# Window-attention phase: pool layout, K/V load schedule and unit order, with finer pacing of the gate and projection filler in both attention phases

A Trainium2 kernel in Tile, reviewed for correctness before it was run.

## The reference

~~~python
import jax, jax.numpy as jnp
from jax import lax
import numpy as np
D_MODEL = 1024
BATCH = 1
SEQ = 2048
DEPTH = 1
GRID_W = 64
HEAD_DIM = 64
A_HEADS = D_MODEL // (2 * HEAD_DIM)
A_KV_HEADS = A_HEADS // 4
A_WINDOW = 128
A_BLOCK = 128
B_HEADS = D_MODEL // (2 * HEAD_DIM)
B_KH_MAX = 8
B_KW = 16
D_FF = 4 * D_MODEL
EPS = 1e-6
A_WIDTH = A_HEADS * HEAD_DIM
A_KV_WIDTH = A_KV_HEADS * HEAD_DIM
B_WIDTH = B_HEADS * HEAD_DIM
IN_WIDTH = A_WIDTH + 2 * A_KV_WIDTH + 3 * B_WIDTH + 2 * D_MODEL
kernel_name = "hybrid_window_gqa_natten_gated_encoder"
def rms_norm(x, g):
    xf = x.astype(jnp.float32)
    var = jnp.mean(xf * xf, axis=-1, keepdims=True)
    return (xf * lax.rsqrt(var + EPS)).astype(x.dtype) * g
def alibi_slopes(n):
    return 2.0 ** (-8.0 * jnp.arange(1, n + 1, dtype=jnp.float32) / n)
def windowed_gqa(q, k, v, sink):
    b, s, _, d = q.shape
    nb = s // A_BLOCK
    grp = A_HEADS // A_KV_HEADS
    qb = q.reshape(b, nb, A_BLOCK, A_KV_HEADS, grp, d)
    pad = ((0, 0), (A_BLOCK, A_BLOCK), (0, 0), (0, 0))
    kp = jnp.pad(k, pad)
    vp = jnp.pad(v, pad)
    slopes = alibi_slopes(A_HEADS).reshape(A_KV_HEADS, grp)
    sink_f = sink.astype(jnp.float32).reshape(A_KV_HEADS, grp)
    scale = d ** -0.5
    def block(i):
        qi = qb[:, i]
        ki = lax.dynamic_slice_in_dim(kp, i * A_BLOCK, 3 * A_BLOCK, axis=1)
        vi = lax.dynamic_slice_in_dim(vp, i * A_BLOCK, 3 * A_BLOCK, axis=1)
        q_pos = i * A_BLOCK + jnp.arange(A_BLOCK)
        k_pos = (i - 1) * A_BLOCK + jnp.arange(3 * A_BLOCK)
        dist = jnp.abs(q_pos[:, None] - k_pos[None, :])
        valid = (dist <= A_WINDOW) & (k_pos[None, :] >= 0) & (k_pos[None, :] < s)
        sc = jnp.einsum('bqkgd,bskd->bkgqs', qi, ki).astype(jnp.float32) * scale
        sc = sc - slopes[:, :, None, None] * dist.astype(jnp.float32)
        sc = jnp.where(valid, sc, -jnp.inf)
        sink_col = jnp.broadcast_to(sink_f[None, :, :, None, None], sc.shape[:-1] + (1,))
        p = jax.nn.softmax(jnp.concatenate([sc, sink_col], axis=-1), axis=-1)[..., :-1]
        return jnp.einsum('bkgqs,bskd->bqkgd', p.astype(v.dtype), vi)
    out = lax.map(block, jnp.arange(nb))
    return jnp.moveaxis(out, 0, 1).reshape(b, s, A_WIDTH)
def neighborhood_attn(q, k, v, rpb):
    b, s, h, d = q.shape
    rows = s // GRID_W
    kh = min(B_KH_MAX, rows)
    qg = q.reshape(b, rows, GRID_W, h, d)
    kg = k.reshape(b, rows, GRID_W, h, d)
    vg = v.reshape(b, rows, GRID_W, h, d)
    cols = jnp.arange(GRID_W)
    col_start = jnp.clip(cols - B_KW // 2, 0, GRID_W - B_KW)
    col_idx = col_start[:, None] + jnp.arange(B_KW)[None, :]
    dc = col_idx - cols[:, None] + (B_KW - 1)
    rpb_f = rpb.astype(jnp.float32)
    scale = d ** -0.5
    def row(r):
        r0 = jnp.clip(r - kh // 2, 0, rows - kh)
        kr = lax.dynamic_slice_in_dim(kg, r0, kh, axis=1)
        vr = lax.dynamic_slice_in_dim(vg, r0, kh, axis=1)
        kn = kr[:, :, col_idx]
        vn = vr[:, :, col_idx]
        qr = lax.dynamic_index_in_dim(qg, r, axis=1, keepdims=False)
        sc = jnp.einsum('bchd,brckhd->bhcrk', qr, kn).astype(jnp.float32) * scale
        dr = r0 + jnp.arange(kh) - r + (B_KH_MAX - 1)
        bias = rpb_f[:, dr[:, None, None], dc[None, :, :]]
        sc = sc + jnp.transpose(bias, (0, 2, 1, 3))[None]
        p = jax.nn.softmax(sc.reshape(b, h, GRID_W, kh * B_KW), axis=-1)
        p = p.reshape(b, h, GRID_W, kh, B_KW).astype(v.dtype)
        return jnp.einsum('bhcrk,brckhd->bchd', p, vn)
    out = lax.map(row, jnp.arange(rows))
    return jnp.moveaxis(out, 0, 1).reshape(b, s, B_WIDTH)
def setup_inputs(seed: int = 0) -> dict:
    key = jax.random.key(seed)
    ks = jax.random.split(key, 14)
    f32 = jnp.float32
    def nrm(k, shape, scale):
        return jax.random.normal(k, shape, f32) * scale
    return {
        "x": nrm(ks[0], (BATCH, SEQ, D_MODEL), 1.0),
        "norm_mix": 1.0 + nrm(ks[1], (DEPTH, D_MODEL), 0.02),
        "w_in": nrm(ks[2], (DEPTH, D_MODEL, IN_WIDTH), D_MODEL ** -0.5),
        "b_gate": nrm(ks[3], (DEPTH, 2 * D_MODEL), 0.01),
        "sink": nrm(ks[4], (DEPTH, A_HEADS), 0.5),
        "rpb": nrm(ks[5], (DEPTH, B_HEADS, 2 * B_KH_MAX - 1, 2 * B_KW - 1), 0.1),
        "w_proj_a": nrm(ks[6], (DEPTH, A_WIDTH, D_MODEL), A_WIDTH ** -0.5),
        "w_proj_b": nrm(ks[7], (DEPTH, B_WIDTH, D_MODEL), B_WIDTH ** -0.5),
        "w_out": nrm(ks[8], (DEPTH, D_MODEL, D_MODEL), D_MODEL ** -0.5),
        "norm_mlp": 1.0 + nrm(ks[9], (DEPTH, D_MODEL), 0.02),
        "w_up": nrm(ks[10], (DEPTH, D_MODEL, D_FF), D_MODEL ** -0.5),
        "w_down": nrm(ks[11], (DEPTH, D_FF, D_MODEL), D_FF ** -0.5),
        "norm_final": 1.0 + nrm(ks[12], (D_MODEL,), 0.02),
    }
def reference(x, norm_mix, w_in, b_gate, sink, rpb, w_proj_a, w_proj_b, w_out,
              norm_mlp, w_up, w_down, norm_final):
    b, s, _ = x.shape
    sizes = [A_WIDTH, A_KV_WIDTH, A_KV_WIDTH, B_WIDTH, B_WIDTH, B_WIDTH, D_MODEL, D_MODEL]
    offsets = [int(o) for o in np.cumsum(sizes)[:-1]]
    for l in range(DEPTH):
        h = rms_norm(x, norm_mix[l])
        z = h @ w_in[l]
        q_a, k_a, v_a, q_b, k_b, v_b, g_a, g_b = jnp.split(z, offsets, axis=-1)
        y_a = windowed_gqa(q_a.reshape(b, s, A_HEADS, HEAD_DIM),
                           k_a.reshape(b, s, A_KV_HEADS, HEAD_DIM),
                           v_a.reshape(b, s, A_KV_HEADS, HEAD_DIM), sink[l])
        y_b = neighborhood_attn(q_b.reshape(b, s, B_HEADS, HEAD_DIM),
                                k_b.reshape(b, s, B_HEADS, HEAD_DIM),
                                v_b.reshape(b, s, B_HEADS, HEAD_DIM), rpb[l])
        gates = jax.nn.sigmoid((jnp.concatenate([g_a, g_b], axis=-1) + b_gate[l])
                               .astype(jnp.float32)).astype(x.dtype)
        merged = (gates[..., :D_MODEL] * (y_a @ w_proj_a[l])
                  + gates[..., D_MODEL:] * (y_b @ w_proj_b[l]))
        x = x + merged @ w_out[l]
        h2 = rms_norm(x, norm_mlp[l])
        x = x + jnp.square(jax.nn.relu(h2 @ w_up[l])) @ w_down[l]
    return rms_norm(x, norm_final)
_drawn_inputs = setup_inputs
def setup_inputs(seed=0):
    import zlib
    import numpy as np
    out = dict(_drawn_inputs(seed))
    spreads = {}
    factors = {'norm_mix': 8.0,
     'b_gate': 39.19,
     'sink': 8.0,
     'rpb': 6.998,
     'norm_mlp': 9.203,
     'norm_final': 8.252}
    for name, (base, spread) in spreads.items():
        noise = np.random.default_rng([zlib.crc32(name.encode()), seed]).standard_normal(out[name].shape)
        drawn = base * np.exp(spread * noise) if base else spread * noise
        out[name] = __import__('jax').numpy.asarray(drawn.astype(out[name].dtype))
    for name, factor in factors.items():
        out[name] = (out[name] * factor).astype(out[name].dtype)
    return out
~~~

## The kernel before

This version passed the check below.

Parts that the change does not touch are left out, as marked.

~~~python
from contextlib import ExitStack, nullcontext
import concourse.bass as bass
import concourse.tile as tile
from concourse import mybir
from concourse.masks import make_identity
from concourse._compat import with_exitstack
F32 = mybir.dt.float32
F32R = mybir.dt.float32r
AF = mybir.ActivationFunctionType
ALU = mybir.AluOpType
PSUM = bass.MemoryType.PSUM
DRAM = bass.MemoryType.DRAM
D = 1024
S = 2048
HD = 64
AH = 8
BH = 8
FF = 4096
EPS = 1e-6
P = 128
KC = D // P
NB = 4
BT = 512
ROWS = 32
GW = 64
NEG = -1.0e30
O_QA, O_KA, O_VA, O_QB, O_KB, O_VB, O_GA, O_GB = 0, 512, 640, 768, 1280, 1792, 2304, 3328
B_R0 = [0, 4, 12, 20]
B_NR = [12, 16, 16, 12]
B_C0 = [0, 8, 24, 40]
B_W = [24, 32, 32, 24]
B_USE = [(0, 1), (0, 2), (0, 2), (1, 2), (1, 2), (2, 2), (2, 2), (3, 1)]
T_ROWS = 26
T_RO = 12
T_COFF = [8, 8, 8, 15]
T_W = [24, 32, 32, 24]
JT = [0, 1, 1, 2]
IT = [0, 1, 1, 2]
# ... lines 39 to 74 left out
def encoder_layer(ctx, tc, x, norm_mix, w_in, b_gate, sink, rpb, w_pa, w_pb, w_out,
                  norm_mlp, w_up, w_down, norm_final, dist_a, mask_b, out):
    nc = tc.nc
    V, A, G, PE, SY = nc.vector, nc.scalar, nc.gpsimd, nc.tensor, nc.sync
    def pool(name, side=None, space=None, stack=None):
        kw = {"reuse_waits": "tile"} if space is not DRAM else {}
        if side:
            kw["side"] = side
        if space:
            kw["space"] = space
        return (stack or ctx).enter_context(tc.tile_pool(name=name, bufs=1, **kw))
    def pools(stack, side, tags, name):
        return {t: pool(f"{name}_{t}", side=side, stack=stack) for t in tags}
    cp = pool("cp", side="left")
# ... lines 89 to 92 left out
    def psum(tag, bufs):
        n_ps[0] += 1
        return pps[tag].tile([P, 512], F32, tag=tag, bufs=bufs, name=f"{tag}_{n_ps[0]}")
    n_t = [0]
    def T(pl, shape, dt, tag, bufs):
        n_t[0] += 1
        pl = pl[tag] if isinstance(pl, dict) else pl
        return pl.tile(shape, dt, tag=tag, bufs=bufs, name=f"{tag}_{n_t[0]}")
    ident = cp.tile([P, P], F32, name="ident")
    make_identity(nc, ident)
    g_mix = cp.tile([P, KC], F32, name="g_mix")
    bg = cp.tile([P, 24], F32, name="bg")
    sink_t = cp.tile([P, AH], F32, name="sink_t")
    power = cr.tile([P, 1], F32, name="power")
    G.memset(power, -0.5)
    warm = cp.tile([P, 1], F32, name="warm")
# ... lines 109 to 115 left out
    qs_a = [[dp.tile([P, 4, 8, P], F32, name=f"qs_a{g}{m}") for m in range(2)] for g in range(2)]
    ks_a = [dp.tile([2, P, S // 2], F32, name=f"ks_a{m}") for m in range(2)]
    vs_a = [dp.tile([2, P, 8, P], F32, name=f"vs_a{m}") for m in range(2)]
    qs_b = [dp.tile([2, P, 4, 4, P], F32, name=f"qs_b{t}") for t in range(4)]
    ks_b = [dp.tile([2, P, S], F32, name=f"ks_b{t}") for t in range(4)]
    vs_b = [dp.tile([4 * GW, 4, 512], F32, name=f"vs_b{t}") for t in range(4)]
    h1d = [dp.tile([D, BT], F32, name=f"h1d{b}") for b in range(2)]
    zg = [[dp.tile([D, BT], F32, name=f"zg{b}{n}") for n in range(2)] for b in range(NB)]
    zp = [[dp.tile([P, BT], F32, name=f"zp{b}{f}") for f in range(8)] for b in range(NB)]
    h1s = {n: dp.tile([BT, BT], F32, name=f"h1sum{n}") for n in (5, 6, 7, 4)}
    y_a = [dp.tile([256, S], F32, name=f"y_a{g}") for g in range(2)]
    y_b = [dp.tile([P, S], F32, name=f"y_b{t}") for t in range(4)]
    x2d = [dp.tile([BT, D], F32, name=f"x2d{b}") for b in range(NB)]
    tabs = [dp.tile([BH, T_ROWS * w], F32, name=f"tab{n}") for n, w in enumerate((24, 32, 24))]
# ... lines 130 to 138 left out
    def slice_of(parts):
        return split_slice(load_slice(parts), V)
    def load_slice(parts):
        raw = T(wp, [P, KC, P], F32, "raw", 3)
        at = 0
# ... lines 144 to 146 left out
        return raw
    def split_slice(raw, eng=G):
        hl = T(wp, [P, 2, KC, P], F32R, "whl", 2)
        split_weights(raw, hl, eng)
        return hl
    def cols(w, c, n=P):
        return w[:, c : c + n]
    def mm3(ps, lh, ll, rh, rl, first, last):
        PE.matmul(ps, lh, rh, start=first, stop=False)
        PE.matmul(ps, lh, rl, start=False, stop=False)
        PE.matmul(ps, ll, rh, start=False, stop=last)
    def feature_tile(ps, hl, pages):
        hi, lo = pages
        for k in range(KC):
            mm3(ps, hl[:, 0, k, :], hl[:, 1, k, :], hi[k // 4][:, k % 4, :], lo[k // 4][:, k % 4, :],
                k == 0, k == KC - 1)
    last_dma = [None]
    def load_tile(pl, tag, bufs, rows):
        t = T(pl, [P, D], F32, tag, bufs)
        last_dma[0] = SY.dma_start(t, rows).ins
        return t
    def rstd_of(pl, t, jp=None, mean=False, small=False):
        st = T(pl, [P, 4], F32, "st", 4)
        junk = T(pl if jp is None else jp, [P, 512], mybir.dt.bfloat16 if small else F32, "junk", 1)
# ... lines 171 to 177 left out
        return r
    def normalised(pl, tiles, jp=None, by_scalar=False, small=False):
        for t in tiles:
            if by_scalar:
# ... lines 182 to 210 left out
    def split(src, hi, lo, eng):
        A.copy(hi, src)
        return eng.tensor_tensor(out=lo, in0=src, in1=hi.bitcast(F32), op=ALU.subtract).ins
    def mm3s(ps, lh, ll, rh, rl, first, last):
        PE.matmul(ps, lh, rh, start=first, stop=False, skip_group_check=True)
        PE.matmul(ps, lh, rl, start=False, stop=False, skip_group_check=True)
# ... lines 217 to 222 left out
    PAGE = [P, 4, BT]
# ... lines 224 to 231 left out
    def zbank(pl, bufs=1):
        n_ps[0] += 1
        return pl.tile([P, 512], F32, tag="b", bufs=bufs, name=f"zb_{n_ps[0]}")
# ... lines 235 to 248 left out
    class Junk(dict):
        def __missing__(self, tag):
            return self
        def tile(self, *a, **k):
            return in_e()[:, 0]
    def x_tiles(pl, b, bufs):
        out = []
        for t in range(4):
# ... lines 257 to 266 left out
    ORDER = (1, 2, 5, 6, 7, 4, 3)
# ... lines 268 to 340 left out
    def in_result(col, b, src, in_psum):
# ... lines 342 to 353 left out
        else:
# ... lines 355 to 357 left out
            A.dma_start(zg[b][f // 8][(f % 8) * P : (f % 8 + 1) * P, :], t)
    def half_tanh(out, z, f):
        A.activation(out, z, AF.Tanh, scale=0.5, bias=bg[:, f : f + 1])
    def in_quad(c, w, lf, right, ybanks=ypool, zbanks=zpool):
# ... lines 362 to 364 left out
        for n in ORDER:
            hl, (rh, rl) = next(lf), right[n]
            for a in range(na):
# ... lines 368 to 394 left out
                elif n == 3:
                    add(V, u2[a], ps, u2[a])
                    in_result(first, 1, u2[a], False)
            yield
    ORDER_3 = (1, 5, 6, 2, 7, 3, 4)
    def in_seeded(c, w, lf, right, b0=0):
        x, y, z = [None] * 2, [None] * 2, [None] * 2
        u2, c22 = [None] * 2, [None] * 2
        for n in ORDER_3:
            hl, (rh, rl) = next(lf), right[n]
            for a in range(w // P):
# ... lines 406 to 411 left out
                for k in range(4):
                    mm3s(ps, hl[:, 0, k, at], hl[:, 1, k, at], rh[:, k], rl[:, k], k == 0 and n in (1, 5), k == 3)
                first, second = c + a * P, c + w + a * P
                if n == 1:
# ... lines 416 to 423 left out
                elif n == 2:
                    in_result(first, b0, ps, True)
                elif n == 7:
                    add(V, c22[a], ps, c22[a])
                    in_result(second, b0 + 1, c22[a], False)
                elif n == 3:
                    add(V, u2[a], ps, u2[a])
                    in_result(first, b0 + 1, u2[a], False)
                elif n == 4:
                    in_result(second, b0, ps, True)
            yield
    def scaled(out, ps, k):
        A.activation(out, ps, AF.Copy, scale=g_mix[:, k : k + 1])
    def scaled_less(out, ps, k, t):
        V.scalar_tensor_tensor(out=out, in0=ps, scalar=g_mix[:, k : k + 1], in1=t, op0=ALU.mult, op1=ALU.subtract)
    gate_quads = [(O_GA + n * BT, 256) for n in range(4)]
    QUADS = [(O_KA, P), (O_QA, 256), (O_QB, 256), *gate_quads[:2], (O_KB, 256), (O_VB, 256), *gate_quads[2:]]
    SECOND = len(QUADS)
    QUADS += [(O_QA, 256), (O_QB, 256), (O_KB, 256), (O_VB, 256), (O_KA, P)]
    def row_half(c, w, p):
        t = in_raw()[:, :, 0 : 2 * w]
        SY.dma_start(t, w_in[0][p * BT : (p + 1) * BT, c : c + 2 * w].rearrange("(k p) f -> p k f", p=P))
        return t
    tiles = [x_tiles(xp, 0, 8), None]
    with nc.allow_non_contiguous_dma(reason="small per-feature vectors"):
        SY.dma_start(g_mix, norm_mix[0].rearrange("(k p) -> p k", p=P))
    ws0 = [kvw() for _ in range(2)]
    for p in range(2):
        SY.dma_start(ws0[p], w_in[0][p * BT : (p + 1) * BT, O_KA : O_KA + 256].rearrange("(k p) f -> p k f", p=P))
    ws1 = [row_half(*QUADS[1], 0)]
    tiles[1] = x_tiles(xp, 1, 8)
    ws1.append(row_half(*QUADS[1], 1))
    with tc.issue_after(last_dma[0]), nc.allow_non_contiguous_dma(reason="small per-feature vectors"):
        SY.dma_start(bg[:, 0:16], b_gate[0].rearrange("(k p) -> p k", p=P))
        SY.dma_start(sink_t, bcast(sink[0], AH))
    G.tensor_scalar(bg[:, 0:16], bg[:, 0:16], 0.5, 1.0, ALU.mult, ALU.mult)
    normalised(xp, tiles[0])
    right = {n: (in_page[n](), in_page[n]()) for n in (1, 2)}
    tbanks = [(tpool, 2), (zpool[0], 1), (tpool, 2), (zpool[1], 1), (ypool[0], 1), (ypool[1], 1)]
    for k in range(KC):
        ps = zbank(*tbanks[k % 6])
        turned(ps, tiles[0], k)
# ... lines 466 to 472 left out
    next(quad0)
    normalised(xp, tiles[1], by_scalar=True)
    next(quad1)
    next(quad1)
    ops2 = []
    def operands2():
        while True:
            yield ops2.pop(0)
    quad2 = in_quad(*QUADS[2], operands2(), right)
    for p in range(2):
        t = T(xp, [P, D], F32, "xin", 8).rearrange("p (k c) -> p k c", k=4)
        c = QUADS[2][0]
        SY.dma_start(t, w_in[0][p * BT : (p + 1) * BT, c : c + 256].rearrange("(k p) f -> p k f", p=P))
        ops2.append(left_parts(t, 256, V))
        if p == 0:
            with tc.issue_after(last_part[0]):
                for o, h, l in zip(halves(t1), *map(halves, right[1])):
                    add(V, o, h.bitcast(F32), l.bitcast(F32))
        next(quad2)
    for n in (5, 3, 6):
        right[n] = (in_page[n](), in_page[n]())
    def page_parts(n, t, eng):
        for s, h, l in zip(halves(t), *map(halves, right[n])):
            split(s, h, l, eng)
    for k in range(KC):
        ps = zbank(*tbanks[k % 6])
        turned(ps, tiles[1], k)
# ... lines 500 to 511 left out
    s_x.close()
    in_page.update({n: ring(s_z, f"zh{n}", PAGE, F32R, 2, "left") for n in (7, 4)})
    for n in (7, 4):
        right[n] = (in_page[n](), in_page[n]())
    next(quad0)
    next(quad1)
    page_parts(6, t1, V)
    for o, h, l in zip(halves(t1), *map(halves, right[2])):
        add(V, o, h.bitcast(F32), o, ALU.subtract)
        add(V, o, o, l.bitcast(F32))
# ... lines 522 to 530 left out
    s_kv.close()
    xp = {**pools(s_z, "right", ("xin",), "x2"), "st": cp}
    ws = in_weights(*QUADS[2])
    def bias_tables():
        rp = rpb[0]
        for n, (w, lo_rel) in enumerate(((24, -8), (32, -8), (24, -15))):
            tb = in_e()[0:BH].rearrange("h a b -> h (a b)")[:, 0 : T_ROWS * w]
            tb3 = tb.rearrange("h (r w) -> h r w", w=w)
            G.memset(tb, 0.0)
            ncol = min(w, 15 - lo_rel + 1)
            first = 15 + lo_rel
            SY.dma_start(tb3[:, T_RO - 7 : T_RO + 8, 0:ncol], rp[:, :, first : first + ncol])
            G.tensor_scalar(tb, tb, 8.0, 1.0, ALU.mult, ALU.mult)
            SY.dma_start(tabs[n], tb)
    wo_d = {n: dp.tile([2, 2, P, 2, BT], F32, name=f"wo_d{n}") for n in range(1, 8)}
# ... lines 546 to 585 left out
    def h1_page(n, src, p=None):
        pages = in_page[n](), in_page[n]()
        for half in range(2):
            t = own().rearrange("p (k c) -> p k c", k=2)
            SY.dma_start(t, src[half * 256 : (half + 1) * 256].rearrange("(k p) t -> p k t", p=P))
            h, l = (halves(page)[half] for page in pages)
            if p is None:
                split(t, h, l, V)
                continue
            for k in range(2):
                kk = 4 * p + 2 * half + k
                scaled(h[:, k], t[:, k], kk)
                scaled_less(l[:, k], t[:, k], kk, h[:, k].bitcast(F32))
        return pages
    def h1_right(out):
        for n in ORDER_3:
# ... lines 602 to 608 left out
    def in_turn(gens):
        for g in gens:
            yield from g
    right2 = {}
    for q in range(2, len(QUADS)):
        prep, steps, b0 = iter(()), 1, 0
        if q == 5:
# ... lines 616 to 620 left out
        elif q == SECOND - 1:
            prep = h1_right(right2)
        elif q == len(QUADS) - 1:
            prep = h1_last(right2)
        elif q >= SECOND:
# ... lines 626 to 633 left out
        lf = list(in_left(ws, QUADS[q][1], (1, 2) if q == 2 else (), ORDER if q == 2 else ORDER_3))
        if q + 1 < len(QUADS):
            ws = in_weights(*QUADS[q + 1])
        if q in (3, 4):
            xt = x_tiles(xp, q - 1, 3)
            normalised(xp, xt, Junk(), by_scalar=True)
        ops2.extend(lf if q == 2 else ())
        for n, _ in enumerate(quad2 if q == 2 else in_seeded(*QUADS[q], iter(lf), right, b0)):
            for _ in range(steps):
                next(prep, None)
            if q in (3, 4) and n < 4:
                turned_out(h1d[q - 3], in_e().rearrange("p k x -> p (k x)"), xt, n)
        for _ in prep:
            pass
    hp = {2: [[right2[n][z] for n in (1, 2)] for z in range(2)],
          3: [[right2[n][z] for n in ("b12", 3)] for z in range(2)]}
    s_z.close()
    s_zp.close()
    s_pp = ExitStack()
    pps.update({t: pool(f"pp_{t}", space=PSUM, stack=s_pp) for t in ("mm", "s", "pt", "av")})
    s_w = ExitStack()
    wp = pools(s_w, "right", ("raw", "whl", "z"), "w")
    s_a = ExitStack()
    ap_ = pools(s_a, "left", ("ka1", "va1", "qa", "sta", "sa", "ya", "dist", "ph", "pl"), "a")
    ap_.update(pools(s_a, "right", ("biasa0", "va0", "ka0", "biasa1"), "a"))
    dist = T(ap_, [P, 384], F32, "dist", 1)
    SY.dma_start(dist, dist_a)
    bias_a = [None] * 2
    def make_bias_a(g):
        t = T(ap_, [P, 4, 384], F32, f"biasa{g}", 1)
        for h in range(4):
            G.tensor_scalar(t[:, h], dist, 2.0 ** -(4 * g + h + 1), 1.0, ALU.mult, ALU.mult)
        bias_a[g] = t
    done, began = [], []
    kas = [T(ap_, [P, 2, S], F32R, f"ka{g}", 1) for g in range(2)]
    vas = [T(ap_, [P, 16, P], F32R, f"va{g}", 1) for g in range(2)]
    def load_kv(g, m):
        k, kd = kas[g][:, :, m * (S // 2) : (m + 1) * (S // 2)], ks_a[m][g]
        SY.dma_start(k[:, 0].bitcast(F32), kd)
        SY.dma_start(k[0:64, 1].bitcast(F32), kd[64:128])
        SY.dma_start(k[64:128, 1].bitcast(F32), kd[0:64])
        SY.dma_start(vas[g][:, 8 * m : 8 * m + 8].bitcast(F32), vs_a[m][g])
    def attn_a(g, i):
        c0, c1 = (1 if i == 0 else 0), (2 if i == 15 else 3)
        lo, hi = c0 * P, c1 * P
        n = hi - lo
        if bias_a[g] is None:
            make_bias_a(g)
        base = (i - 1) * P
        q = T(ap_, [P, 4, P], F32R, "qa", 3)
        began.append(SY.dma_start(q.bitcast(F32), qs_a[g][i // 8][:, :, i % 8]).ins)
        ka, v = kas[g], vas[g]
        s = T(ap_, [P, 4, 384], F32, "sa", 4)
        st = T(ap_, [P, 8, 4], F32, "sta", 8)
        mx, nm, sm, es, ri = (st[:, k, :] for k in range(5))
        for h in range(4):
            ps = psum("s", 3)
            PE.matmul(ps[:, :n], q[:, h, :], ka[:, 0, base + lo : base + hi], start=True, stop=False)
            PE.matmul(ps[:, :n], q[:, h, :], ka[:, 1, base + lo : base + hi], start=False, stop=True)
            V.tensor_tensor_reduce(out=s[:, h, lo:hi], in0=ps[:, :n], in1=bias_a[g][:, h, lo:hi], scale=1.0,
                                   scalar=sink_t[:, 4 * g + h : 4 * g + h + 1], op0=ALU.add, op1=ALU.max,
                                   accum_out=mx[:, h : h + 1])
        A.activation(nm, mx, AF.Copy, scale=-1.0)
        V.tensor_tensor(out=es, in0=sink_t[:, 4 * g : 4 * g + 4], in1=mx, op=ALU.subtract)
        A.activation(es, es, AF.Exp)
        for h in range(4):
            A.activation(s[:, h, lo:hi], s[:, h, lo:hi], AF.Exp, bias=nm[:, h : h + 1], accum_out=sm[:, h : h + 1])
        V.tensor_tensor(out=sm, in0=sm, in1=es, op=ALU.add)
        V.reciprocal(ri, sm)
        for h in range(4):
            G.tensor_scalar(s[:, h, lo:hi], s[:, h, lo:hi], ri[:, h : h + 1], 0.5, ALU.mult, ALU.mult)
        yield
        po = psum("av", 1)
        for c in range(c0, c1):
            pt = psum("pt", 2)
            for h in range(4):
                PE.transpose(pt[:, h * P : (h + 1) * P], s[:, h, c * P : (c + 1) * P], ident)
            ph = T(ap_, [P, 512], F32R, "ph", 3)
            pl = T(ap_, [P, 512], F32R, "pl", 3)
            A.copy(ph, pt)
            V.tensor_tensor(out=pl, in0=pt, in1=ph.bitcast(F32), op=ALU.subtract)
            PE.matmul(po, v[:, i - 1 + c, :], ph, start=c == c0, stop=False)
            last = PE.matmul(po, v[:, i - 1 + c, :], pl, start=False, stop=c == c1 - 1).ins
        done.append(last)
        t = T(ap_, [64, 512], F32, "ya", 2)
        A.copy(t, po[64:128, :])
        V.tensor_tensor(out=t, in0=po[0:64, :], in1=t, op=ALU.add)
        flush(queue=SY)
        put(y_a[g].rearrange("(h d) t -> d h t", d=64)[:, :, i * P : (i + 1) * P],
            t.rearrange("d (h q) -> d h q", h=4))
    def chain(gens):
        for k, g in enumerate(gens):
            if k + 2 < len(gens):
                next(gens[k + 2])
            if 0 < k < len(gens) - 1:
                next(gens[k + 1])
            yield from g
    def drive(units, live, last, ahead=2):
        for u in units:
            next(u)
            live.append(u)
            if len(live) > ahead:
                next(live.pop(0), None)
        while last and live:
            next(live.pop(0), None)
    def paced(filler, pieces, total, lag):
        for n in pieces:
            at = min(n * 32 // total - lag, 31)
            with tc.issue_after(done[at]) if at >= 0 else nullcontext():
                next(filler, None)
    def gate_tile(f, blocks):
        raw = load_slice([(cols(w_in[0], O_GA + f * P), KC)])
        yield
        hl = split_slice(raw)
        yield
        for b in blocks:
            ps = psum("mm", 2)
            feature_tile(ps, hl, hp[b])
            z = T(wp, [P, 2, BT], F32, "z", 3)[:, 0]
            half_tanh(z, ps, f)
            A.dma_start(zg[b][f // 8][(f % 8) * P : (f % 8 + 1) * P, :], z)
            yield
    ypages = [None] * NB
    def y_page(b):
        hi, lo = (in_page[(1, 2, 6, 3)[b]]() for _ in range(2))
        for g in range(2):
            raw = T(wp, [P, KC, P], F32, "raw", 3).rearrange("p (c a) t -> p c (a t)", c=2)
            SY.dma_start(raw, y_a[g][:, b * BT : (b + 1) * BT].rearrange("(c p) t -> p c t", p=P))
            split(raw, halves(hi)[g], halves(lo)[g], V)
        ypages[b] = hi, lo
    def proj_tile(f):
        raw = load_slice([(cols(w_pa[0], f * P), 4)])
        yield
        hl = T(wp, [P, 2, KC, P], F32R, "whl", 2)
        split(raw[:, 0:4], hl[:, 0, 0:4], hl[:, 1, 0:4], V)
        yield
        for b in (0, 2):
            z = T(wp, [P, 2, BT], F32, "z", 3)
            for j in range(2):
                SY.dma_start(z[:, j], zg[b + j][0][f * P : (f + 1) * P, :])
            for j in range(2):
                if ypages[b + j] is None:
                    y_page(b + j)
                hi, lo = ypages[b + j]
                ps = psum("mm", 2)
                for c in range(4):
                    mm3(ps, hl[:, 0, c, :], hl[:, 1, c, :], hi[:, c], lo[:, c], c == 0, c == 3)
                V.scalar_tensor_tensor(out=z[:, j], in0=z[:, j], scalar=1.0, in1=ps, op0=ALU.add, op1=ALU.mult)
                put(zp[b + j][f], z[:, j])
            yield
    fill = [gate_tile(f, (2, 3)) for f in range(16)] + [proj_tile(f) for f in range(8)]
    for n in (0, 0, 1):
        next(fill[n])
    next(fill[1])
    fill = chain(fill)
    make_bias_a(1)
    live = []
    load_kv(1, 0)
    load_kv(1, 1)
    load_kv(0, 0)
    load_kv(0, 1)
    drive((attn_a(1, i) for i in range(14)), live, False)
    paced(fill, range(11), 22, 3)
    drive((attn_a(g, i) for g in (1, 0) for i in range(14 if g else 0, 16)), live, True)
    paced(fill, range(11, 22), 22, 3)
    del done[:]
    flush(queue=SY)
    s_a.close()
    s_b = ExitStack()
    bp = pools(s_b, "right", ("masks", "qb", "braw0", "biass", "stb", "kb0", "biasl", "braw1", "kb1"), "b")
    bp.update(pools(s_b, "left", ("sb0", "sb1", "sb2", "vb0", "vb1", "vb2", "phb", "plb", "yb"), "b"))
    boff, bstart, btotal = bias_layout()
    last_exp, n_raw = [None], [0]
    yb = T(bp, [P, BT], F32, "yb", 1)
    masks = T(bp, [P, btotal], F32, "masks", 1)
    with tc.issue_after(began[20]):
        SY.dma_start(masks, mask_b)
    jstart = {0: bstart[0], 1: bstart[2], 2: bstart[4]}
    def make_bias_b(h, jt):
        j = (0, 1, 3)[jt]
        w = B_W[j]
        t = T(bp, [P, 40 * w], F32, "biasl" if jt == 1 else "biass", 1 if jt == 1 else 2)
        raw = T(bp, [P, 512], F32, f"braw{(n_raw[0] + 1) % 2 if n_raw[0] > 1 else 0}", 1)[:, : 16 * w]
        n_raw[0] += 1
        first = h * T_ROWS * w + (T_RO - 11) * w + (B_C0[j] - 16 * j - 15 + T_COFF[j])
        src = bass.AP(tabs[jt].tensor, tabs[jt].offset + first, [[w, 8], [1, 16], [1, 16 * w]])
        with tc.issue_after(began[20]):
            SY.dma_start(raw, src)
        for i in (0, 1, 3):
# ... lines 823 to 837 left out
    def attn_b(n_u, h, j, k, bias):
        e, t = h % 2, h // 2
        w, jt = B_W[j], JT[j]
        kp = 4 * w
        q = T(bp, [P, 4, P], F32R, "qb", 3)
        SY.dma_start(q.bitcast(F32), qs_b[t][e][:, :, j])
# ... lines 844 to 851 left out
        for i in range(4):
            n = B_NR[i] * w
            ps = psum("s", 3)
            for z in range(2):
                PE.matmul(ps[:, :n], q[:, i, :],
                          kv[:, z, B_R0[i] // 4 : (B_R0[i] + B_NR[i]) // 4, 4 * B_C0[j] : 4 * (B_C0[j] + w)],
                          start=z == 0, stop=z == 1)
            o = boff[(jt, IT[i])]
            si = T(bp, [P, 512], F32, f"sb{n_u % 3}", 4)
            V.tensor_tensor_reduce(out=si[:, :n], in0=ps[:, :n], in1=bias[:, o : o + n], scale=1.0, scalar=-3.0e38,
                                   op0=ALU.add, op1=ALU.max, accum_out=mx[:, i : i + 1])
            s.append(si)
        A.activation(nm, mx, AF.Copy, scale=-0.125)
        for i in range(4):
            n = B_NR[i] * w
            last_exp[0] = A.activation(s[i][:, :n], s[i][:, :n], AF.Exp, bias=nm[:, i : i + 1], scale=0.125,
                                       accum_out=sm[:, i : i + 1]).ins
        V.reciprocal(ri, sm)
        for i in range(4):
            n = B_NR[i] * w
            G.tensor_scalar(s[i][:, :n], s[i][:, :n], ri[:, i : i + 1], 0.5, ALU.mult, ALU.mult)
        yield
        flush(queue=SY)
        po = psum("av", 1)
        first = True
        for pair in range(4):
            pt = psum("pt", 2)
            at, pieces = 0, []
            for c in (2 * pair, 2 * pair + 1):
                i0, ni = B_USE[c]
                for i in range(i0, i0 + ni):
                    rr = (4 * c - B_R0[i]) * w
                    PE.transpose(pt[:kp, at + (i - i0) * P : at + (i - i0 + 1) * P], s[i][:, rr : rr + kp], ident)
                pieces.append((c, i0, ni, at))
                at += ni * P
            ph = T(bp, [P, 512], F32R, "phb", 3)
            pl = T(bp, [P, 512], F32R, "plb", 3)
            A.copy(ph[:kp, :at], pt[:kp, :at])
            V.tensor_tensor(out=pl[:kp, :at], in0=pt[:kp, :at], in1=ph[:kp, :at].bitcast(F32), op=ALU.subtract)
            if pair == 0:
                pieces.reverse()
            for c, i0, ni, o in pieces:
                for z, src in enumerate((ph, pl)):
                    last = PE.matmul(po[:, i0 * P : (i0 + ni) * P], v[:kp, c, :],
                              src[:kp, o : o + ni * P], start=first, stop=(c == 7 and z == 1),
                              skip_group_check=True).ins
                    first = False
        done.append(last)
        at = n_u % 2 * 64
        y = yb[at : at + 64]
        A.copy(y, po[64 - at : 128 - at, :])
        V.tensor_tensor(out=y, in0=po[at : at + 64, :], in1=y, op=ALU.add)
        put(y_b[t].rearrange("(e d) (i j t) -> e d i j t", e=2, i=4, j=4)[e, :, :, j, :],
            y.rearrange("d (i t) -> d i t", i=4))
    def all_b():
        for h in range(BH):
            k = load_k(h)
            for n, j in enumerate((0, 3, 1, 2) if h == 0 else range(4)):
                if j != 2:
                    bias = make_bias_b(h, JT[j])
                u = attn_b(4 * h + n, h, j, k, bias)
                next(u)
                yield u
    def ahead_of(units, n):
        ready = []
        for u in units:
            ready.append(u)
            if len(ready) > n:
                yield ready.pop(0)
        yield from ready
    units = ahead_of(all_b(), 1)
    drive((next(units) for _ in range(15)), live, False)
    paced(fill, range(11), 21, 3)
    flush(queue=SY)
    drive(units, live, True)
    flush(queue=SY)
    s_b.close()
    s_pg = ExitStack()
    p4 = pools(s_pg, "right", ("yraw",), "m")
    ring_r = ring(s_pg, "pgr", [P, 2, 2, BT], F32R, 4)
    p4.update(pools(s_pg, "right", ("z",), "m"))
    ring_l = [None]
    def load_y(m):
        ys = {}
        for j in range(2):
            ys[j] = [ring_r() for _ in range(2)]
            for c in range(4):
                raw = T(p4, [P, BT], F32, "yraw", 4)
                SY.dma_start(raw, y_b[c][:, (2 * m + j) * BT : (2 * m + j + 1) * BT])
                t = ys[j][c // 2]
                hc, lc = (t[:, z, c % 2].rearrange("p (r j c) -> p j r c", r=8, j=4) for z in range(2))
                raw = flipped(raw)
                A.copy(hc, raw)
                V.tensor_tensor(out=lc, in0=raw, in1=hc.bitcast(F32), op=ALU.subtract)
            yield ys
    first_y = load_y(0)
    for _ in range(2):
        next_y = next(first_y)
    paced(fill, range(11, 26), 21, 3)
    flush(queue=SY)
    s_h.close()
    s_pp.close()
    pms = [pool(f"pm{i}", space=PSUM) for i in range(8)]
    n_b = [0]
    def bank_at(i):
        n_b[0] += 1
        return pms[i].tile([P, 512], F32, tag="b", bufs=1, name=f"b_{n_b[0]}")
    h2d = [dp.tile([D, BT], F32, name=f"h2d{b}") for b in range(NB)]
    s_wo = ExitStack()
    p4x = pools(s_wo, "left", ("junk", "gt", "ht", "xr"), "m")
    s_m = ExitStack()
    ring_l[0] = ring(s_m, "pgl", [P, 2, 2, BT], F32R, 6, "left")
    p4x.update(pools(s_m, "left", ("m0", "m1", "m2", "m3"), "m"))
    p4x["st"] = cp
    gain = turned_gain(T(p4x, [P, P], F32, "gt", 1), norm_mlp)
    with nc.allow_non_contiguous_dma(reason="small per-feature vectors"):
        SY.dma_start(g_mix, norm_mlp[0].rearrange("(k p) -> p k", p=P))
    n_bank = [0]
# ... lines 970 to 972 left out
    ats = [None] + [[dp.tile([P, 2, BT], F32, name=f"at{n}_{k}") for k in range(16)] for n in range(1, 8)]
    s_up = ExitStack()
    up_page, up_rings = {}, {}
    def up_homes(*tags):
        made = {}
        for t in tags:
# ... lines 979 to 982 left out
            if t[:2] == "bh":
                up_page[int(t[2])] = made[t]
        up_rings.update(made)
    n_whl = [0]
    def up_whl():
        n_whl[0] += 1
        return (up_rings["whla"] if n_whl[0] % 3 == 1 else up_rings["whlb"])()
    def up_weights(q, behind=None):
        ws = []
        for p in range(2):
            w = up_rings["raw"]()
            with tc.issue_after(behind) if behind else nullcontext():
                SY.dma_start(w, w_up[0][p * BT : (p + 1) * BT, q * BT : (q + 1) * BT].rearrange("(k p) f -> p k f", p=P))
            ws.append(w)
        return ws
    def up_left(ws, behind=None):
# ... lines 999 to 1002 left out
    def up_left_steps(ws, out, behind=None):
        a11, a21 = ws[0][:, :, 0:256], ws[0][:, :, 256:512]
        a12, a22 = ws[1][:, :, 0:256], ws[1][:, :, 256:512]
        def parts(src, eng):
            hl = up_whl()
            split(src, hl[:, 0], hl[:, 1], eng)
            return hl
        with tc.issue_after(behind) if behind else nullcontext():
            out[1] = parts(a11, V)
        yield
        s1 = up_rings["S"]()
        with tc.issue_after(behind) if behind else nullcontext():
            add(V, s1, a21, a22)
        out[5] = parts(s1, V)
# ... lines 1017 to 1030 left out
    h2s_d = {n: dp.tile([BT, BT], F32, name=f"h2sum{n}") for n in (5, 6, 7, 4)}
    h2p_d = {n: [dp.tile([BT, BT], F32, name=f"h2part{n}{z}") for z in range(2)] for n in (1, 5)}
# ... lines 1033 to 1035 left out
    def parts_ahead(n):
        src = h2d[2] if n == 1 else h2s_d[n]
        for k in range(4):
            lo, hi = up_rings["chunk"](), up_rings["chunk"]()
            with tc.issue_after(stored[0]) if k == 0 and stored[0] else nullcontext():
                SY.dma_start(lo, src[k * P : (k + 1) * P, :])
            yield
# ... lines 1043 to 1048 left out
    def ahead(k):
        b = {}
        for j, p in ((0, 0), (1, 0), (1, 1), (0, 1)):
            b[p, j] = up_rings["chunk"]()
            with tc.issue_after(stored[0]):
                SY.dma_start(b[p, j], h2d[2 + j][p * BT + k * P : p * BT + (k + 1) * P, :])
            by_gain(b[p, j], 4 * p + k)
# ... lines 1056 to 1061 left out
    def up_right(m):
# ... lines 1063 to 1069 left out
        def parts(n, src):
            hi, lo = up_page[n](), up_page[n]()
            for s, h, l, e in zip(halves(src), halves(hi), halves(lo), (V, V)):
                last = split(s, h, l, e)
            right[n] = (hi, lo)
            page_done[0] = last
        def less(out, a, c):
            for o, x, y in zip(halves(out), halves(a), halves(c)):
                add(V, o, x, y, ALU.subtract)
        def made(n):
# ... lines 1080 to 1082 left out
        def loaded(n):
            right[n] = up_page[n](), up_page[n]()
            for t, d in zip(right[n], h2p_d[n]):
                SY.dma_start(t.bitcast(F32), d.rearrange("(k p) t -> p k t", p=P))
        if m:
# ... lines 1088 to 1123 left out
    def up_quad(m, q, lf, right, spread):
        x, y, z = [None] * 2, [None] * 2, [None] * 2
        c1, u2, c11, c22 = [None] * 2, [None] * 2, [None] * 2, [None] * 2
        def plus(out, ps, c):
            return add(V, by_token(out), by_place(ps), by_token(c))
        def keep(n, a, c):
            stored[0] = SY.dma_start(ats[n][2 * q + a][:, m], c).ins
        for n in (1, 5, 6, 2, 7, 4, 3):
            hl, (rh, rl) = lf[n], right[n]
            last = None
            for a in range(2):
                if n == 1:
# ... lines 1136 to 1142 left out
                for k in range(4):
                    mm3s(ps, hl[:, 0, k, at], hl[:, 1, k, at], rh[:, k], rl[:, k], k == 0 and n in (1, 5, 6), k == 3)
                if n == 1:
                    c1[a] = up_rings["c"]()
                    A.copy(by_token(c1[a]), by_place(ps))
                elif n == 6:
                    u2[a] = up_rings["c"]()
                    last = plus(u2[a], ps, c1[a])
                elif n == 2:
                    c11[a] = up_rings["c"]()
                    squared(c11[a], ps)
                    keep(1, a, c11[a])
                elif n == 7:
                    c22[a] = up_rings["c"]()
                    plus(c22[a], ps, c1[a])
                    last = plus(c22[a], z[a], c22[a])
                    squared(c22[a])
                    keep(4, a, c22[a])
                elif n == 4:
                    last = plus(c1[a], ps, c1[a])
                    squared(c1[a])
                    keep(2, a, c1[a])
                elif n == 3:
                    a11, a12, a21, a22 = c11[a], c1[a], u2[a], c22[a]
                    last = plus(a21, ps, a21)
                    squared(a21)
                    s1, s2, s4 = up_rings["c"](), up_rings["c"](), up_rings["c"]()
# ... lines 1170 to 1176 left out
                    keep(3, a, s4)
            if last:
                with tc.issue_after(last):
                    next(spread, None)
    started = []
# ... lines 1182 to 1194 left out
    ORDER_O = (1, 2, 5, 6, 3, 7, 4)
# ... lines 1196 to 1357 left out
    X, Y, Z, W = ([r() for _ in range(8)] for r in rows)
    SY.dma_start(gf, bcast(norm_final, D))
    G.tensor_scalar(gf, gf, float(D) ** 0.5, 1.0, ALU.mult, ALU.mult)
    def left(n, k, part=None):
        raw, hl = da(), dah()
        use = slice(0, 2) if part is None else slice(part, part + 1)
# ... lines 1364 to 1479 left out
_INS = ["x", "norm_mix", "w_in", "b_gate", "sink", "rpb", "w_proj_a", "w_proj_b", "w_out",
        "norm_mlp", "w_up", "w_down", "norm_final"]
_OUTS = [((1, 2048, 1024), "float32")]
def kernel(**inputs):
# ... lines 1484 to 1492 left out
    for name, a in named:
        arrays[f"in_{name}_dram"] = a
        args.append(nc.dram_tensor(f"in_{name}_dram", a.shape, _mybir.dt.from_np(a.dtype), kind="ExternalInput").ap())
    for i, (shape, dtype) in enumerate(_OUTS):
        dt = _mybir.dt.from_np(_np.dtype(dtype))
        args.append(nc.dram_tensor(f"out_{i}_dram", shape, dt, kind="ExternalOutput").ap())
# ... lines 1499 to 1504 left out
~~~

## The change

The change spreads the gate and projection matmuls more evenly between attention matmuls. Filler tiles are cut into quarter or half accumulation pieces, and each piece but the first few of each phase is issued behind a particular attention transpose recorded in `marks`, 92 in the first phase and 128 in the second. Window attention starts on the first half of group 1's keys, runs all of group 0, then finishes group 1, so the K/V halves are loaded in stages instead of all up front. The last two gate tiles run as a pair with block 3 first, and y pages take rings 6 and 3 first, so those pages free early; `biasa1` moves to the left pools.

~~~diff
--- before.py
+++ after.py
@@ -653,19 +653,19 @@
     pps.update({t: pool(f"pp_{t}", space=PSUM, stack=s_pp) for t in ("mm", "s", "pt", "av")})
     s_w = ExitStack()
     wp = pools(s_w, "right", ("raw", "whl", "z"), "w")
     s_a = ExitStack()
-    ap_ = pools(s_a, "left", ("ka1", "va1", "qa", "sta", "sa", "ya", "dist", "ph", "pl"), "a")
-    ap_.update(pools(s_a, "right", ("biasa0", "va0", "ka0", "biasa1"), "a"))
+    ap_ = pools(s_a, "left", ("dist", "sta", "qa", "biasa1", "ka1", "va1", "sa", "ya", "ph", "pl"), "a")
+    ap_.update(pools(s_a, "right", ("biasa0", "va0", "ka0"), "a"))
     dist = T(ap_, [P, 384], F32, "dist", 1)
     SY.dma_start(dist, dist_a)
     bias_a = [None] * 2
     def make_bias_a(g):
         t = T(ap_, [P, 4, 384], F32, f"biasa{g}", 1)
         for h in range(4):
             G.tensor_scalar(t[:, h], dist, 2.0 ** -(4 * g + h + 1), 1.0, ALU.mult, ALU.mult)
         bias_a[g] = t
-    done, began = [], []
+    marks, began = [], []
     kas = [T(ap_, [P, 2, S], F32R, f"ka{g}", 1) for g in range(2)]
     vas = [T(ap_, [P, 16, P], F32R, f"va{g}", 1) for g in range(2)]
     def load_kv(g, m):
         k, kd = kas[g][:, :, m * (S // 2) : (m + 1) * (S // 2)], ks_a[m][g]
@@ -706,16 +706,16 @@
         po = psum("av", 1)
         for c in range(c0, c1):
             pt = psum("pt", 2)
             for h in range(4):
-                PE.transpose(pt[:, h * P : (h + 1) * P], s[:, h, c * P : (c + 1) * P], ident)
+                last = PE.transpose(pt[:, h * P : (h + 1) * P], s[:, h, c * P : (c + 1) * P], ident).ins
+            marks.append(last)
             ph = T(ap_, [P, 512], F32R, "ph", 3)
             pl = T(ap_, [P, 512], F32R, "pl", 3)
             A.copy(ph, pt)
             V.tensor_tensor(out=pl, in0=pt, in1=ph.bitcast(F32), op=ALU.subtract)
             PE.matmul(po, v[:, i - 1 + c, :], ph, start=c == c0, stop=False)
-            last = PE.matmul(po, v[:, i - 1 + c, :], pl, start=False, stop=c == c1 - 1).ins
-        done.append(last)
+            PE.matmul(po, v[:, i - 1 + c, :], pl, start=False, stop=c == c1 - 1)
         t = T(ap_, [64, 512], F32, "ya", 2)
         A.copy(t, po[64:128, :])
         V.tensor_tensor(out=t, in0=po[0:64, :], in1=t, op=ALU.add)
         flush(queue=SY)
@@ -735,28 +735,41 @@
             if len(live) > ahead:
                 next(live.pop(0), None)
         while last and live:
             next(live.pop(0), None)
-    def paced(filler, pieces, total, lag):
-        for n in pieces:
-            at = min(n * 32 // total - lag, 31)
-            with tc.issue_after(done[at]) if at >= 0 else nullcontext():
-                next(filler, None)
-    def gate_tile(f, blocks):
-        raw = load_slice([(cols(w_in[0], O_GA + f * P), KC)])
-        yield
-        hl = split_slice(raw)
-        yield
-        for b in blocks:
-            ps = psum("mm", 2)
-            feature_tile(ps, hl, hp[b])
-            z = T(wp, [P, 2, BT], F32, "z", 3)[:, 0]
-            half_tanh(z, ps, f)
-            A.dma_start(zg[b][f // 8][(f % 8) * P : (f % 8 + 1) * P, :], z)
-            yield
+    def paced(filler, given, total, span, lag, tail=0, last=False):
+        while given[0] < total:
+            at = given[0] * (span + lag) // (total - tail) - lag
+            if at >= len(marks):
+                if not last:
+                    return
+                at = len(marks) - 1
+            with tc.issue_after(marks[at]) if at >= 0 else nullcontext():
+                next(filler)
+            given[0] += 1
+    def in_chunks(ps, hl, pages):
+        hi, lo = pages
+        for k in range(KC):
+            mm3(ps, hl[:, 0, k, :], hl[:, 1, k, :], hi[k // 4][:, k % 4, :], lo[k // 4][:, k % 4, :],
+                k == 0, k == KC - 1)
+            if k % 2 and k < KC - 1:
+                yield
+    def gate_tiles(*fs):
+        raws = [load_slice([(cols(w_in[0], O_GA + f * P), KC)]) for f in fs]
+        yield
+        hls = [split_slice(raw) for raw in raws]
+        yield
+        for b in (3, 2) if len(fs) > 1 else (2, 3):
+            for f, hl in zip(fs, hls):
+                ps = psum("mm", 2)
+                yield from in_chunks(ps, hl, hp[b])
+                z = T(wp, [P, 2, BT], F32, "z", 3)[:, 0]
+                half_tanh(z, ps, f)
+                A.dma_start(zg[b][f // 8][(f % 8) * P : (f % 8 + 1) * P, :], z)
+                yield
     ypages = [None] * NB
     def y_page(b):
-        hi, lo = (in_page[(1, 2, 6, 3)[b]]() for _ in range(2))
+        hi, lo = (in_page[(6, 3, 1, 2)[b]]() for _ in range(2))
         for g in range(2):
             raw = T(wp, [P, KC, P], F32, "raw", 3).rearrange("p (c a) t -> p c (a t)", c=2)
             SY.dma_start(raw, y_a[g][:, b * BT : (b + 1) * BT].rearrange("(c p) t -> p c t", p=P))
             split(raw, halves(hi)[g], halves(lo)[g], V)
@@ -777,27 +790,32 @@
                 hi, lo = ypages[b + j]
                 ps = psum("mm", 2)
                 for c in range(4):
                     mm3(ps, hl[:, 0, c, :], hl[:, 1, c, :], hi[:, c], lo[:, c], c == 0, c == 3)
+                    if c == 1:
+                        yield
                 V.scalar_tensor_tensor(out=z[:, j], in0=z[:, j], scalar=1.0, in1=ps, op0=ALU.add, op1=ALU.mult)
                 put(zp[b + j][f], z[:, j])
-            yield
-    fill = [gate_tile(f, (2, 3)) for f in range(16)] + [proj_tile(f) for f in range(8)]
+                yield
+    fill = [gate_tiles(f) for f in range(14)] + [gate_tiles(14, 15)] + [proj_tile(f) for f in range(8)]
     for n in (0, 0, 1):
         next(fill[n])
     next(fill[1])
     fill = chain(fill)
     make_bias_a(1)
-    live = []
+    live, given = [], [0]
+    units_a = [(1, i) for i in range(5)] + [(0, i) for i in range(16)] + [(1, i) for i in range(5, 16)]
     load_kv(1, 0)
-    load_kv(1, 1)
+    drive((attn_a(g, i) for g, i in units_a[:2]), live, False)
     load_kv(0, 0)
-    load_kv(0, 1)
-    drive((attn_a(1, i) for i in range(14)), live, False)
-    paced(fill, range(11), 22, 3)
-    drive((attn_a(g, i) for g in (1, 0) for i in range(14 if g else 0, 16)), live, True)
-    paced(fill, range(11, 22), 22, 3)
-    del done[:]
+    drive((attn_a(g, i) for g, i in units_a[2:14]), live, False)
+    with tc.issue_after(began[6]):
+        load_kv(0, 1)
+        load_kv(1, 1)
+    paced(fill, given, 84, 92, 12)
+    drive((attn_a(g, i) for g, i in units_a[14:]), live, True)
+    paced(fill, given, 84, 92, 12, last=True)
+    del marks[:]
     flush(queue=SY)
     s_a.close()
     s_b = ExitStack()
     bp = pools(s_b, "right", ("masks", "qb", "braw0", "biass", "stb", "kb0", "biasl", "braw1", "kb1"), "b")
@@ -880,24 +898,24 @@
             for c in (2 * pair, 2 * pair + 1):
                 i0, ni = B_USE[c]
                 for i in range(i0, i0 + ni):
                     rr = (4 * c - B_R0[i]) * w
-                    PE.transpose(pt[:kp, at + (i - i0) * P : at + (i - i0 + 1) * P], s[i][:, rr : rr + kp], ident)
+                    last = PE.transpose(pt[:kp, at + (i - i0) * P : at + (i - i0 + 1) * P], s[i][:, rr : rr + kp], ident)
                 pieces.append((c, i0, ni, at))
                 at += ni * P
+            marks.append(last.ins)
             ph = T(bp, [P, 512], F32R, "phb", 3)
             pl = T(bp, [P, 512], F32R, "plb", 3)
             A.copy(ph[:kp, :at], pt[:kp, :at])
             V.tensor_tensor(out=pl[:kp, :at], in0=pt[:kp, :at], in1=ph[:kp, :at].bitcast(F32), op=ALU.subtract)
             if pair == 0:
                 pieces.reverse()
             for c, i0, ni, o in pieces:
                 for z, src in enumerate((ph, pl)):
-                    last = PE.matmul(po[:, i0 * P : (i0 + ni) * P], v[:kp, c, :],
+                    PE.matmul(po[:, i0 * P : (i0 + ni) * P], v[:kp, c, :],
                               src[:kp, o : o + ni * P], start=first, stop=(c == 7 and z == 1),
-                              skip_group_check=True).ins
+                              skip_group_check=True)
                     first = False
-        done.append(last)
         at = n_u % 2 * 64
         y = yb[at : at + 64]
         A.copy(y, po[64 - at : 128 - at, :])
         V.tensor_tensor(out=y, in0=po[at : at + 64, :], in1=y, op=ALU.add)
@@ -920,9 +938,10 @@
                 yield ready.pop(0)
         yield from ready
     units = ahead_of(all_b(), 1)
     drive((next(units) for _ in range(15)), live, False)
-    paced(fill, range(11), 21, 3)
+    given = [0]
+    paced(fill, given, 108, 128, 4, 10)
     flush(queue=SY)
     drive(units, live, True)
     flush(queue=SY)
     s_b.close()
@@ -946,9 +965,9 @@
             yield ys
     first_y = load_y(0)
     for _ in range(2):
         next_y = next(first_y)
-    paced(fill, range(11, 26), 21, 3)
+    paced(fill, given, 108, 128, 4, 10, True)
     flush(queue=SY)
     s_h.close()
     s_pp.close()
     pms = [pool(f"pm{i}", space=PSUM) for i in range(8)]
~~~

## The check

The check is the build for the chip, then a run in the instruction-level simulator with its race detector on. The run must end, and the outputs must be finite and agree with the reference within bounds. The ways it can end:

A. it passes
B. a data race: two accesses to the same memory (SBUF, PSUM or DRAM) that nothing orders, a PSUM bank conflict among them
C. a semaphore race: a wait that different increments can meet, or an increment or clear that is not ordered with a wait and can change what the wait sees
D. deadlock or hang: instructions wait on each other for ever, whether the build finds the cycle, the simulator stops, or the run times out
E. NaN or inf turns up in an output or on the way
F. wrong values: finite, but they differ from the reference by more than the check allows
G. a read of memory that was never written or still holds another tile's data, or an access out of bounds
H. the build refuses the kernel: no space, an operand or instruction that the hardware rules do not allow, or a check of the builder such as low-precision accumulation
I. the chip stops the program with an error

## The review, before the run

**K halves against the units that read them (least trusted).** `load_kv(g, m)` writes tokens `m * 1024` to `(m + 1) * 1024` of `kas[g]` and `vas[g]`. Before the change, all four calls preceded every unit. Now `load_kv(0, 1)` and `load_kv(1, 1)` come after `drive(... units_a[2:14] ...)`.

`units_a` has (1,0)…(1,4) at indices 0–4 and (0,0)…(0,15) at 5–20. The slice `[2:14]` therefore ends with index 12 = (0,7) and index 13 = (0,8). `drive` calls `next(u)` at once, which traces everything before the first `yield`, including the score matmuls on `ka[:, 0, base + lo : base + hi]` and `ka[:, 1, ...]`.

- (0,6): base 640, keys 640–1023. Inside half 0.
- (0,7): base 768, keys 768–1151. 128 keys lie in half 1.
- (0,8): base 896, keys 896–1279. 256 keys lie in half 1.

No instruction traced so far has written `kas[0][:, :, 1024:]`. Dependencies follow trace order, so these reads gain no edge from the later load. The load instead becomes a write that waits for the reads. `tc.issue_after(began[6])` only gives the DMAs a lower bound on issue order; it cannot place them before readers already traced.

The tile holds its slot since `load_kv(0, 0)`, so the build has no slot reason to object. The `ka0` bytes sit in the right-hand stack where earlier phases kept their tiles, so the read meets bytes of an earlier tile, or memory never written.

**V halves.** Second halves lag by two units. At the end of that drive, 12 of 14 have run, up to (0,6), which uses V blocks 5–7. (0,7) reads block 8 after `load_kv(0, 1)`. Safe.

**Group 1.** (1,4) reads keys 384–767, in half 0. (1,5) onward is traced after `load_kv(1, 1)`. Safe.

**Piece counts.** A single gate has 10 yields, of which the chain's lookahead takes 2, leaving 8. The pair leaves 16 and each projection 8. That is 14·8 + 16 + 8·8 = 192 = 84 + 108, so the bare `next(filler)` never runs out.

**Marks.** Phase A: 2·(14·3 + 2·2) = 92. Phase B: 32·4 = 128. The first phase A pass sees 34 marks, gives 38 pieces and returns. The second asks for at most index 90. Phase B clamps to 127. No index error, and `began[20]` exists.

**`whl`, 2 slots.** The pair's second split is traced before gate 13 runs, and needs gate 13's slot. Gate 13 needs nothing from that split, so other ready work can finish it. Likewise the first projection split waits for gate 14's last use. These are delays, not cycles.

**`raw`, 3 slots.** At the pair's load, raws 13, 14 and 15 are live: exactly three. The y-page raws share the two slots left beside one lookahead raw, as before.

**Pages.** Block 3 of the pair finishes before block 2, matching the new order (6, 3, 1, 2) if block 3 occupies rings 6 and 3. If it does not, the writes still wait for release.

**PSUM.** Splitting an accumulation into pieces lets other matmuls run between them, but each group keeps its own `mm` bank. The Trainium skill's PSUM page says a starting matmul clears status bits only within its own bank, so partial sums survive.

**SBUF space.** Moving `biasa1` (6 KiB per partition) from right to left leaves the two-ended total unchanged.

**Ordering edges.** Each mark is an attention transpose and attention never waits for filler, so the new PE edges close no cycle.

**Numerics.** The arithmetic and accumulation order within each group are unchanged.

The first fault should be the score matmul of unit (0,7) reading `kas[0]` from token 1024. If those bytes had never been owned by any tile, it would be a read of memory never written.

A 4%, B 2%, C 1%, D 4%, E 6%, F 3%, G 77%, H 2%, I 1%

Forecast: G.

## The result

The version read memory that it had not written, or went out of bounds.

~~~text
RuntimeError: Attempt to read data for sbuf tensor ka0_475_4519 (id: 478) accessed memory that's potentially conflicting with
  - zwhl_462_4299 (line 100, id: 465)
~~~

## The repair

A later version passed the same check. Against the failing version:

~~~diff
--- before.py
+++ after.py
@@ -801,22 +801,23 @@
         next(fill[n])
     next(fill[1])
     fill = chain(fill)
     make_bias_a(1)
     live, given = [], [0]
     units_a = [(1, i) for i in range(5)] + [(0, i) for i in range(16)] + [(1, i) for i in range(5, 16)]
     load_kv(1, 0)
     drive((attn_a(g, i) for g, i in units_a[:2]), live, False)
     load_kv(0, 0)
-    drive((attn_a(g, i) for g, i in units_a[2:14]), live, False)
-    with tc.issue_after(began[6]):
+    drive((attn_a(g, i) for g, i in units_a[2:8]), live, False)
+    with tc.issue_after(began[5]):
         load_kv(0, 1)
         load_kv(1, 1)
+    drive((attn_a(g, i) for g, i in units_a[8:14]), live, False)
     paced(fill, given, 84, 92, 12)
     drive((attn_a(g, i) for g, i in units_a[14:]), live, True)
     paced(fill, given, 84, 92, 12, last=True)
     del marks[:]
     flush(queue=SY)
     s_a.close()
     s_b = ExitStack()
     bp = pools(s_b, "right", ("masks", "qb", "braw0", "biass", "stb", "kb0", "biasl", "braw1", "kb1"), "b")
     bp.update(pools(s_b, "left", ("sb0", "sb1", "sb2", "vb0", "vb1", "vb2", "phb", "plb", "yb"), "b"))
~~~

## Why

**The fault.** The second half of group 0's keys is loaded after units that read it.

`load_kv(g, m)` writes tokens `m * (S // 2)` to `(m + 1) * (S // 2)`, so `load_kv(0, 0)` fills 0–1023 of `kas[0]` and `load_kv(0, 1)` fills 1024–2047. The failing version has this order:

- `load_kv(0, 0)`
- `drive((attn_a(g, i) for g, i in units_a[2:14]), live, False)`
- `load_kv(0, 1)` and `load_kv(1, 1)`

In `units_a`, indices 0–4 are (1,0) to (1,4), and (0,i) stands at index 5 + i. The slice `[2:14]` therefore ends with (0,7) and (0,8).

`drive` calls `next(u)` on each unit as it arrives. That emits everything up to the unit's first `yield`, the score matmuls on `ka[:, 0, base + lo : base + hi]` and `ka[:, 1, base + lo : base + hi]` included. With `base = (i - 1) * P`:

- (0,6) reads 640–1023, which is loaded.
- (0,7) reads 768–1151, of which 128 keys are not loaded.
- (0,8) reads 896–1279, of which 256 keys are not loaded.

When those reads are emitted, no write to these bytes of `kas[0]` has been emitted, so they have no producer to wait for. The later load can only be ordered behind them. `with tc.issue_after(began[6]):` puts the loads behind a query load and does not pull them ahead of readers emitted earlier.

The tile already had its slot from `load_kv(0, 0)`, so the build went through. Bytes that the read touched still belonged to `zwhl_462_4299`, an earlier tile, and the simulator refused the read of `ka0_475_4519`.

**The repair.** The drive is cut in two. `units_a[2:8]` ends at index 7, which is (0,2) and reads up to key 511. The two loads follow, and `units_a[8:14]` then emits (0,3) to (0,8). Each read of `kas[0]` beyond token 1023 now comes after `load_kv(0, 1)` and depends on it. This cures the fault and does not merely silence the check.

The cut itself does not alter the unit order, because `live` carries over between the calls. The change from `began[6]` to `began[5]` moves the lower bound of the loads from the query load of (0,1) to that of (0,0). By the reasoning above it could not cure the fault alone; that variant is not run.

The repaired version keeps the new pool layout, the `marks` pacing, the paired gate tiles, the page order and the split accumulations, and it passed. They were not the cause.

**Not settled.** The message names the tile but not the unit or the matmul. (0,7) is the first in code order that reads unloaded keys, and (0,8) does so as well. V and group 1 were safe by the counting: the second half of (0,7), which reads V block 8, and all of (1,5) come after the loads.

## On a chip

Yes, by the code: nothing makes the score matmuls of (0,7) and (0,8) wait for their last keys, so they would multiply the queries with whatever earlier tiles left in those bytes and yield wrong attention rows. The simulator stopped at the read, so no such values were shown and no chip run is shown.

## The review in hindsight

The review was right on the letter and, as far as the message shows, on the place. The deciding step was to expand the slice into units: "index 12 = (0,7) and index 13 = (0,8)". It then set the key ranges 768–1151 and 896–1279 against a half that ends at 1023.

It also separated the two stages of a unit. K is read before the first `yield`, V only two units later, so it placed the fault in K alone, and the tool named `ka0`. It saw correctly that `tc.issue_after(began[6])` gives only a lower bound.

It left open whether the bytes were an earlier tile's or never written. The message settles that for the refused read: it touched bytes of an earlier tile, `zwhl_462_4299`. The places it closed as safe (piece counts, marks, `whl` and `raw` slots, pages, PSUM groups) are unchanged in the version that passed.

## What to carry to other kernels

When a load that stood ahead of a loop is split and moved between batches of work, work out for each batch the range it reads of each tile and compare it with what has been written at that line. Count a pipelined unit by stage: the stage that runs ahead reads its operands earlier than the unit's finish suggests. A whole tile gets its slot from a write to any part of it, so a read of the unwritten part can pass the build, and an edge that holds a load back does not make earlier readers wait for it.
